# A change to a kernel

A Trainium2 kernel in raw Bass. Each change is traced through the code before it is run; then its result is given, and at the end why.

## The inputs

From the reference program:

~~~python
D_MODEL = 1024
BATCH = 1
SEQ = 1024
DEPTH = 2
N_MIXERS = 2
PLE_DIM = 256
CONV_DIM = D_MODEL
CONV_WIDTH = 31
HEAD_DIM = 64
HEADS_PER_GROUP = 8
DILATION_GROUPS = ((128, 1), (512, 4), (2048, 16))
N_GROUPS = len(DILATION_GROUPS)
QKV_DIM = N_GROUPS * HEADS_PER_GROUP * HEAD_DIM
ATTN_OUT_DIM = HEADS_PER_GROUP * HEAD_DIM
BLOCK = 128
ROPE_THETA = 500000.0
ROT_DIM = HEAD_DIM // 4
EPS = 1e-6
NEG_INF = -1e30
N_CONV_LAYERS = (DEPTH + 1) // 2
N_ATTN_LAYERS = DEPTH // 2
OUT_SCALE = (2.0 * DEPTH) ** -0.5
PLE_SCALE = 0.5
DEPTH_2 = 1
GRID_W = 64
NA_HEADS = 8
NA_HEAD_DIM = 64
NA_WIDTH = NA_HEADS * NA_HEAD_DIM
NA_ROWS = 8
NA_COLS = 16
RET_HEADS = 4
RET_QK_DIM = 64
RET_V_DIM = 2 * RET_QK_DIM
RET_QK_WIDTH = RET_HEADS * RET_QK_DIM
RET_V_WIDTH = RET_HEADS * RET_V_DIM
RET_CHUNK = 128
ROPE_BASE = 10000.0
MIX_WIDTH = NA_WIDTH + RET_V_WIDTH
IN_WIDTH = 3 * NA_WIDTH + 2 * RET_QK_WIDTH + 2 * RET_V_WIDTH
D_FF = 4 * D_MODEL
NEG = -1e30
F32 = jnp.float32
def setup_inputs(seed=0):
    out = dict(first_inputs(seed))
    for name, value in second_inputs(seed + 1).items():
        if name != "x":
            out[name + "_2"] = value
    return out
def setup_inputs(seed=0):
    import zlib
    import numpy as np
    out = dict(_drawn_inputs(seed))
    spreads = {}
    factors = {'norm_g': 8.0,
     'conv_dw_b': 6.37,
     'conv_ln_g': 8.0,
     'conv_ln_b': 8.0,
     'attn_q_norm': 8.0,
     'attn_k_norm': 8.0,
     'ple_norm_g': 64.0,
     'na_rpb_2': 200.0,
     'ret_norm_gain_2': 51.17,
     'norm_mix_2': 10.303,
     'norm_mlp_2': 51.744,
     'norm_final_2': 19.182}
    for name, (base, spread) in spreads.items():
        noise = np.random.default_rng([zlib.crc32(name.encode()), seed]).standard_normal(out[name].shape)
        drawn = base * np.exp(spread * noise) if base else spread * noise
        out[name] = __import__('jax').numpy.asarray(drawn.astype(out[name].dtype))
    for name, factor in factors.items():
        out[name] = (out[name] * factor).astype(out[name].dtype)
    return out
~~~

## The kernel

This version passes the check below. Parts that the changes do not touch are left out, as marked.

~~~python
from collections import defaultdict
from contextlib import ExitStack, contextmanager
import concourse.bass as bass
from concourse import mybir
F32 = mybir.dt.float32
F32R = mybir.dt.float32r
I32 = mybir.dt.int32
ALU = mybir.AluOpType
ACT = mybir.ActivationFunctionType
AX = mybir.AxisListType
P = 128
D = 1024
T = 1024
KT = D // P
HALF = 512
PLE_K = 2
CONV_W = 31
PAD = CONV_W - 1
HD = 64
ROT_HALF = HD // 8
PAIRS = 4
GROUPS = 3
BLOCKS = T // P
GRID_W = 64
# ... lines 25 to 29 left out
SCALE = HD**-0.5
# ... lines 31 to 37 left out
POOL_TAPS = 11
# ... lines 39 to 52 left out
NA_KEYS = [(0, 4, False), (0, 4, False), (0, 5, True), (1, 5, True), (2, 5, True), (3, 5, True),
# ... lines 54 to 58 left out
class Tally:
# ... lines 60 to 63 left out
        self.ab = 0
    def now(self, name, back=0):
        at = self.base[name] - back
        for i, per in self.loops:
            at = i * per.get(name, 0) + at
        return at
    def next(self, name, n=1):
        self.base[name] += n
        return self.now(name)
    @contextmanager
    def loop(self, eng, count, **per):
        start = dict(self.base)
        with eng.Fori(0, count) as i:
            self.loops.append((i, per))
            yield i
            self.loops.pop()
        found = {k: v - start.get(k, 0) for k, v in self.base.items() if v != start.get(k, 0)}
        assert found == per, f"one pass raises {found}"
        for k, v in per.items():
            self.base[k] = start.get(k, 0) + count * v
class Region:
    def __init__(self, nc, *spans):
        self.nc, self.spans = nc, [list(s) for s in spans]
    def take(self, name, shape, dt=F32):
# ... lines 88 to 90 left out
        for span in self.spans:
            if span[1] - span[0] >= n:
                at = span[0]
# ... lines 94 to 97 left out
def build(nc, x, p, positions, vecs, dw, w, wp, rpb, decay, masks, na_masks, rot, mats, diffs, stats_dram, out,
          stop=99):
    with ExitStack() as ctx:
# ... lines 101 to 105 left out
        S = Semaphores()
# ... lines 107 to 116 left out
        HA = split_pair("HA", HA0, KT)
# ... lines 118 to 159 left out
        qT, kT, vT, q_in, k_in, cosT, sinT = (
# ... lines 161 to 167 left out
        mask = ra.take("mask", [P, 3 * P])
        st = ra.take("st", [P, GROUPS, BLOCKS, 2, 2])
# ... lines 170 to 173 left out
        sc = [at_q.take(f"sc{i}", [P, 2, 2 * P]) for i in range(2)]
# ... lines 175 to 201 left out
        AB = [ctx.enter_context(nc.psum_tensor(f"ps_{n}", [P, T], F32)) for n in "AB"]
# ... lines 203 to 205 left out
        UNITS = [(h, b) for h in range(2) for b in range(BLOCKS)]
# ... lines 207 to 227 left out
        def _(sp):
            n = Tally()
            def weight_pair(t):
                for q in range(2):
                    sp.wait_ge(S[f"w_ready{q}"], n.now(f"w_ready{q}"))
                    n.next(f"w_ready{q}")
                    sp.dma_start(w_raw[q][:, :, :], w[t + q]).then_inc(S[f"w_loaded{q}"], 16)
            for q in range(2):
                sp.sem_inc(S[f"w_ready{q}"], 1)
# ... lines 237 to 247 left out
            if stop == 2:
# ... lines 249 to 251 left out
                sp.wait_ge(S["stored"], 16 * PAIRS)
# ... lines 253 to 271 left out
        def _(pool):
# ... lines 273 to 275 left out
            def split_lo(q):
                pool.wait_ge(S["w_rounded"], n.next("w_rounded"))
                pool.tensor_tensor(w_lo[q][:, :, :], w_raw[q][:, :, :], w_hi[q][:, :, :].bitcast(F32),
                                   ALU.subtract).then_inc(S[f"w_ready{q}"], 1)
            def split_weights(q):
                pool.wait_ge(S[f"w_loaded{q}"], n.next(f"w_loaded{q}", 16))
                pool.wait_ge(S[f"lin_done{q}"], n.next(f"lin_done{q}"))
# ... lines 283 to 287 left out
            def add_taps(u, part, first=False):
                for j in range(ADD_ENDS[part], ADD_ENDS[part + 1]):
                    if j == 0:
                        pool.wait_ge(S["tap_product"], n.next("tap_product"))
                        if not first:
                            pool.wait_ge(S["y_ready"], n.now("y_ready"))
                            n.next("y_ready")
                    pool.wait_ge(S["tap_product"], n.next("tap_product"))
                    if j > 0:
                        pool.wait_ge(S["pool_tap"], n.now("pool_tap"))
                    pool.tensor_tensor(accp[u][:, :], (tap_out[0] if j == 0 else accp[u])[:, :],
                                       tap_out[(j + 1) % 2][:, :], ALU.add).then_inc(S["pool_tap"], 1)
# ... lines 300 to 322 left out
            with n.loop(pool, (N_USE - W_TILES["conv_in"]) // 2 - 1, w_loaded0=16, w_loaded1=16, lin_done0=1,
                        lin_done1=1, w_rounded=2):
# ... lines 325 to 331 left out
        def _(pe):
            n = Tally()
            def take_ab():
                b = n.ab
                n.ab ^= 1
                pe.wait_ge(S[f"ab_free{b}"], n.now(f"ab_free{b}"))
                n.next(f"ab_free{b}")
                return b
            def take_cd():
                b = n.cd
                n.cd ^= 1
                pe.wait_ge(S[f"cd_free{b}"], n.now(f"cd_free{b}"))
                n.next(f"cd_free{b}")
                return b
            def products(b, q, h, ks, w0=0, first=True, last=True):
                hi, lo = h
                for k in ks:
                    for step, (wt, act) in enumerate(((w_hi[q], hi), (w_hi[q], lo), (w_lo[q], hi))):
                        for c in range(2):
                            cols = slice(c * HALF, (c + 1) * HALF)
                            op = pe.matmul(AB[b][:, cols], wt[:, w0 + k, :], act[:, k, cols],
                                           start=(first and k == ks[0] and step == 0),
                                           stop=(last and k == ks[-1] and step == 2))
                return op
            def linear(q, h, pre=None):
                pe.wait_ge(S[f"w_ready{q}"], n.next(f"w_ready{q}"))
                b = take_ab()
                for k in range(KT):
                    if pre:
                        pre(k)
                    op = products(b, q, h, [k], first=(k == 0), last=(k == KT - 1))
                op.then_inc(S[f"lin_done{q}"], 1)
                return b
            def column_sums(src, m, b, first=True, last=True):
                for c in range(2):
                    cols = slice(c * HALF, (c + 1) * HALF)
                    op = pe.matmul(CD[b][:, cols], m[:, :], src[:, cols], start=first, stop=last)
# ... lines 369 to 372 left out
            def opening(q, h):
                split = n.base["h_ready"]
                linear(q, h, pre=lambda k: pe.wait_ge(S["h_ready"], split + k + 1))
                n.next("h_ready", KT)
                norm_stats()
            for b in range(2):
                pe.sem_inc(S[f"ab_free{b}"], 1)
            pe.wait_ge(S["ones_loaded"], 16)
            opening(0, HA)
            for t in range(1, 5):
                linear(t % 2, HA)
            with n.loop(pe, KT // 2 - 1, w_ready0=3, w_ready1=3, ab_free0=3, ab_free1=3):
                for t in range(6):
                    linear((t + 1) % 2, HA)
            linear(1, HA)
# ... lines 388 to 398 left out
            linear(0, HA, pre=z_ready)
            linear(1, HA)
            with n.loop(pe, KT // 2 - 1, w_ready0=1, w_ready1=1, ab_free0=1, ab_free1=1):
                for t in range(2):
                    linear(t, HA)
            def gated_side(h, p_sb):
                def side_tile(t):
                    pe.wait_ge(S[f"wp_loaded{t}"], n.next(f"wp_loaded{t}", 16))
                    b = take_ab()
                    for k in range(PLE_K):
                        for c in range(2):
                            cols = slice(c * HALF, (c + 1) * HALF)
                            op = pe.matmul(AB[b][:, cols], wp_sb[t][:, k, :], p_sb[k][:, cols],
                                           start=(k == 0), stop=(k == PLE_K - 1))
                    op.then_inc(S["side_done"], 1)
                opening(0, h)
# ... lines 415 to 417 left out
                linear(1, h)
                side_tile(1)
                with n.loop(pe, KT // 2 - 1, w_ready0=1, w_ready1=1, ab_free0=2, ab_free1=2, wp_loaded0=16,
                            wp_loaded1=16):
                    for t in range(2):
                        linear(t, h)
# ... lines 424 to 429 left out
            def scores(u, keys, q, k):
                h, bq = UNITS[u]
                k0, nk = keys(bq)
                b = take_ab()
                rows = slice(HD * h, HD * h + HD)
                for c in range(0, nk, 4):
                    cn = min(4, nk - c)
                    op = pe.matmul(AB[b][:, c * P:(c + cn) * P], q[rows, bq * P:(bq + 1) * P],
                                   k[rows, (k0 + c) * P:(k0 + c + cn) * P], start=True, stop=True)
# ... lines 439 to 444 left out
            def values(u, b, keys, t, v):
                h, bq = UNITS[u]
                k0, nk = keys(bq)
                pe.wait_ge(S["turned_copied"], n.next("turned_copied"))
                for c in range(nk):
                    op = pe.matmul(CD[b][:, OC:T], t[u % 2][:, c * P:(c + 1) * P],
                                   v[:, k0 + c, HD * h:HD * h + HD], start=(c == 0), stop=(c == nk - 1))
                op.then_inc(S["unit_done"], 1)
            def attention(keys, q, k, v_t, s, t, v):
                slots = {}
                for u in range(len(UNITS) + 2):
                    if u < len(UNITS):
                        scores(u, keys, q, k)
                    if u == 1:
                        turn(lambda c: v_t[:, c * P:(c + 1) * P], BLOCKS)[1].then_inc(S["v_turned"], 1)
                    if 1 <= u <= len(UNITS):
                        pe.wait_ge(S["probs_ready"], n.next("probs_ready"))
                        _, nk = keys(UNITS[u - 1][1])
                        slots[u - 1], op = turn(lambda c: s[(u - 1) % 2][:, c * P:(c + 1) * P], nk)
# ... lines 464 to 478 stand in the diff
                        turn(lambda c: vT[:, c * P:(c + 1) * P], BLOCKS)[1].then_inc(S["v_turned"], 1)
                    if 1 <= u <= BLOCKS:
                        pe.wait_ge(S["probs_ready"], n.next("probs_ready"))
                        nk, s = attn_keys(g, u - 1)[1], sc[(u - 1) % 2]
                        slots[u - 1], op = turn(lambda c: s[:, c // nk, c % nk * P:(c % nk + 1) * P], 2 * nk)
                        op.then_inc(S["turned"], 1)
                    if u >= 2:
                        k0, nk, _ = attn_keys(g, u - 2)
                        pe.wait_ge(S["turned_copied"], n.next("turned_copied"))
                        for h in range(2):
                            for c in range(nk):
                                at = (h * nk + c) * P
                                op = pe.matmul(CD[slots[u - 2]][:, T - P + HD * h:T - P + HD * h + HD],
                                               pt[u % 2][:, at:at + P], V[:, k0 + c, HD * h:HD * h + HD],
                                               start=(c == 0), stop=(c == nk - 1))
                        op.then_inc(S["unit_done"], 1)
            def head_squares(name):
                pe.wait_ge(S[name + "_sq"], n.next(name + "_sq"))
                column_sums(tmp, head_ones, take_cd()).then_inc(S[name + "_sum"], 1)
            def linear_around(q, at, middle):
                pe.wait_ge(S[f"w_ready{q}"], n.next(f"w_ready{q}"))
                b = take_ab()
# ... lines 501 to 511 stand in the diff
                pe.wait_ge(S["O_scaled"], n.next("O_scaled"))
                b = take_cd()
                for c in range(2):
                    half = CD[b][:, c * HALF:(c + 1) * HALF]
                    todo = [(0, 4 * c + i, half[:, i * P:(i + 1) * P], ident[:, :]) for i in range(4)]
                    todo += [(1, 2 * r + c, half.rearrange("p (t r) -> p r t", r=4)[:, r, :], ident[:, :])
                             for r in range(4)]
                    todo += [(2, r // 2, half.rearrange("p (t r) -> p r t", r=16)[:, r, :],
                              ident[:, (r % 2) * HD + c * 32:(r % 2) * HD + c * 32 + 32]) for r in range(16)]
                    for i, (g, blk, dst, sel) in enumerate(todo):
                        op = pe.matmul(dst, O[:, g, blk, :], sel, start=(i == 0), stop=(i == len(todo) - 1),
                                       skip_group_check=True)
# ... lines 524 to 541 stand in the diff
            pair(last=True)
            if stop < 3:
                return
            def ys_ready(k):
                pe.wait_ge(S["ys_ready"], k + 1)
            def out_half(t, half, pre=None):
                if half == 0:
                    pe.wait_ge(S[f"w_ready{t}"], n.next(f"w_ready{t}"))
                b = take_ab()
                for k in range(PAIRS):
                    if pre:
                        pre(k)
                    op = products(b, t, YS, [k], w0=half * PAIRS, first=(k == 0), last=(k == PAIRS - 1))
                op.then_inc(S["half_done"] if half == 0 else S[f"lin_done{t}"], 1)
# ... lines 556 to 562 left out
            gated_side(HA, p_b)
# ... lines 564 to 567 left out
            with n.loop(pe, PAIRS // 2, w_ready0=3, w_ready1=3, ab_free0=19, ab_free1=19, cd_free0=18, cd_free1=18,
# ... lines 569 to 573 left out
                for t in range(2):
                    linear(t, HB)
                    linear(t ^ 1, HB)
                    if t == 1:
                        turn_out()
                    linear(t, HB)
                    attention(lambda bq: NA_KEYS[bq][:2], nqT, nkT, nvT, nsc, npt, nV)
                turn_out()
            with n.loop(pe, RET_HEADS // 2, w_ready0=3, w_ready1=3, ab_free0=11, ab_free1=11, cd_free0=5, cd_free1=5,
                        rqk_ready=1, r_sq_ready=2):
                def evacuated(b):
                    pe.wait_ge(S[f"ab_free{b}"], n.now(f"ab_free{b}"))
                bq = linear(0, HB)
                bk = linear(1, HB)
# ... lines 588 to 591 left out
                bv = linear(0, HB)
                linear(1, HB)
# ... lines 594 to 596 left out
                v_copied = n.now(f"cd_free{turned}")
                pe.wait_ge(S["rqk_ready"], n.next("rqk_ready"))
                for h in range(2):
                    rows = slice(HD * h, HD * h + HD)
                    slots = []
                    for jt in range(BLOCKS + 1):
                        if jt < BLOCKS:
                            b = take_ab()
                            slots.append(b)
                            for c in range(2):
                                cols = slice(c * HALF, (c + 1) * HALF)
                                op = pe.matmul(AB[b][:, cols], rkT[rows, jt * P:(jt + 1) * P], rqT[rows, cols],
# ... lines 609 to 613 left out
                        if jt >= 1:
                            evacuated(slots[jt - 1])
                            for c in range(2):
                                cols = slice(c * HALF, (c + 1) * HALF)
# ... lines 618 to 620 left out
                    if h == 0:
                        bv = linear(0, HB)
                    pe.wait_ge(S[f"cd_free{out_b}"], n.now(f"cd_free{out_b}"))
                    column_sums(r_m1, ones, take_cd()).then_inc(S["r_sum"], 1)
                    if h == 0:
                        linear(1, HB)
# ... lines 627 to 629 left out
                        v_copied = n.now(f"cd_free{turned}")
# ... lines 631 to 636 left out
            linear(0, HB, pre=mix_ready)
            linear(1, HB)
            with n.loop(pe, KT // 2 - 1, w_ready0=1, w_ready1=1, ab_free0=1, ab_free1=1):
                for t in range(2):
                    linear(t, HB)
            if stop < 6:
                return
            def down():
                def u_ready(k):
                    pe.wait_ge(S["u_ready"], n.next("u_ready"))
                linear(0, HB, pre=u_ready)
                for t in range(1, KT):
                    linear(t % 2, HB)
            opening(0, HA)
            for t in range(1, KT):
                linear(t % 2, HA)
            down()
            with n.loop(pe, FF_CHUNKS - 1, w_ready0=8, w_ready1=8, ab_free0=8, ab_free1=8, u_ready=KT):
                for t in range(KT):
                    linear(t % 2, HA)
# ... lines 657 to 659 left out
        def _(act):
# ... lines 661 to 664 left out
            def after(name):
                act.wait_ge(S[name], n.next(name))
            def pass_ab(count=1):
                for _ in range(count):
                    n.next(f"ab_free{n.ab}")
                    n.ab ^= 1
            def after_ab():
                b = n.ab
                n.ab ^= 1
                act.wait_ge(S[f"ab_free{b}"], n.next(f"ab_free{b}"))
# ... lines 675 to 679 left out
            def inverse_root(dst, b, scale, done):
                act.activation(dst, CD[b][:, :], ACT.Ln, scale=scale, bias=eps[:, :]).then_inc(S[f"cd_free{b}"], 1)
                act.wait_ge(S[f"cd_free{b}"], n.now(f"cd_free{b}"))
# ... lines 683 to 687 left out
            def absorb(gain, hi, xs):
                settle()
                act.activation(hi, xs, ACT.Identity, scale=gain).then_inc(S["hi_ready"], 1)
                act.wait_ge(S["ssum_added"], n.now("ssum_added"))
# ... lines 692 to 694 left out
            def round_weights(q, first=False):
                act.wait_ge(S[f"w_loaded{q}"], n.next(f"w_loaded{q}", 16))
                if not first:
                    act.wait_ge(S[f"lin_done{q}"], n.next(f"lin_done{q}"))
# ... lines 699 to 702 left out
            for k in range(KT):
                act.wait_ge(S[f"x_loaded{k}"], 16)
                absorb(col("norm0", k), HA[0][:, k, :], X[:, k, :])
                if k in (1, 3):
                    round_weights(k // 2, first=True)
# ... lines 708 to 711 left out
            def tap_products(u, c, part):
                if part == 0:
                    act.wait_ge(S["glu_ready"], n.next("glu_ready"))
                    act.wait_ge(S["tap_product"], n.now("tap_product"))
# ... lines 716 to 719 left out
                for j in range(TAP_ENDS[part], TAP_ENDS[part + 1]):
                    at = CONV_W - POOL_TAPS + j
                    if j != 1:
                        sums = 0 if j == 0 else max(j - 2, 1)
                        act.wait_ge(S["pool_tap"], n.now("pool_tap") + sums)
                    act.activation(tap_out[j % 2][:, :], ypad[u][:, at:at + T], ACT.Identity,
                                   scale=act_dw[:, at:at + 1]).then_inc(S["tap_product"], 1)
# ... lines 727 to 729 left out
            def sigmoid():
                pass_ab()
                after_ab()
                act.activation(sig[:, :], sig[:, :], ACT.Sigmoid).then_inc(S["sig_ready"], 1)
            def gate(c):
                after_ab()
# ... lines 736 to 751 left out
            with n.loop(act, KT // 2 - 1, ab_free0=3, ab_free1=3, w_loaded0=48, w_loaded1=48, lin_done0=3,
                        lin_done1=3, glu_ready=2, act_dw_ready=2, pool_tap=2 * (POOL_TAPS - 1),
# ... lines 754 to 774 left out
            for k in range(KT + 1):
# ... lines 776 to 779 left out
                if k >= 1:
                    after("ln_gated")
                    act.copy(HA[0][:, k - 1, :], Y[:, k - 1, :]).then_inc(S["z_hi"], 1)
            def absorb_sum(name, h):
                with n.loop(act, KT // 2, ab_free0=1, ab_free1=1, ssum_added=2) as i:
                    for t in range(2):
                        after_ab()
                        absorb(dcol(name, i * 2 + t), h[0][:, i * 2 + t, :], X[:, i * 2 + t, :])
            absorb_sum("ple0", HB)
            def gated_side(layer, name, h, p_sb):
# ... lines 790 to 794 left out
                def side_pass(i, last):
                    for t in range(2):
                        m = i * 2 + t
                        after_ab()
# ... lines 799 to 802 left out
                        if not last:
                            act.dma_start(wp_sb[t][:, :, :], wp[layer, m + 2]).then_inc(S[f"wp_loaded{t}"], 16)
                with n.loop(act, KT // 2 - 1, ab_free0=2, ab_free1=2, x_new=2, ssum_added=2) as i:
# ... lines 806 to 809 left out
            gated_side(0, "norm1", HA, p_a)
# ... lines 811 to 815 left out
            act.dma_start(mask[:, :], masks).then_inc(S["mask_loaded"], 16)
            def attention(keys, s, t, v, stats):
                def probabilities(u):
                    h, bq = UNITS[u]
                    nk = keys(bq)[1]
                    after_ab()
                    act.activation(s[u % 2][:, 0:nk * P], s[u % 2][:, 0:nk * P], ACT.Exp, scale=-1.0,
# ... lines 823 to 828 left out
                for u in range(len(UNITS)):
                    nk = keys(UNITS[u][1])[1]
                    after("turned")
                    b, _ = next_cd()
                    if u >= 2:
                        after("unit_done")
                    act.copy(t[u % 2][:, 0:nk * P], CD[b][:, 0:nk * P]).then_inc(S["turned_copied"], 1)
                    if u + 2 < len(UNITS):
                        probabilities(u + 2)
                after("unit_done")
                after("unit_done")
# ... lines 840 to 846 stand in the diff
                                            accum_out=st[:, g, u, h, 1:2])
                    op.then_inc(S["probs_ready"], 1)
                probabilities(0)
                probabilities(1)
                after("v_turned")
                b, free = next_cd()
                act.copy(V[:, :, :].rearrange("p b d -> p (b d)"), CD[b][:, :]).then_inc(free, 1)
                for u in range(BLOCKS):
                    nk = attn_keys(g, u)[1]
                    after("turned")
                    b, _ = next_cd()
                    if u >= 2:
                        after("unit_done")
                    act.copy(pt[u % 2][:, 0:2 * nk * P], CD[b][:, 0:2 * nk * P]).then_inc(S["turned_copied"], 1)
                    if u + 2 < BLOCKS:
                        probabilities(u + 2)
                after("unit_done")
                after("unit_done")
# ... lines 865 to 868 left out
            def roots(between=None):
                for name, src, root, dst in (("q", q_in, q_root, qT), ("k", k_in, k_root, kT)):
                    after_ab()
# ... lines 872 to 875 left out
                    for at in (0, HD):
                        for d, e in ((0, ROT_HALF), (ROT_HALF, 0)):
                            act.dma_start(dst[at + d:at + d + ROT_HALF, :], src[at + e:at + e + ROT_HALF, :]) \
# ... lines 879 to 881 left out
                    inverse_root(root[:, :], b, 1.0 / HD, name + "_root_ready")
# ... lines 883 to 885 left out
            def pair(j, last):
                def load_stats(g):
                    act.wait_ge(S["stats_stored"], n.now("stats_stored"))
                    for own in range(GROUPS):
# ... lines 890 to 892 left out
                for g in range(GROUPS):
# ... lines 894 to 896 left out
                    dilated(g)
                    act.wait_ge(S["probs_ready"], n.next("probs_ready", BLOCKS))
                    for src, dst in stats_moves(st[:, g], g, g):
                        act.dma_start(dst, src).then_inc(S["stats_stored"], 16)
                        n.next("stats_stored", 16)
                load_stats(GROUPS - 1)
                after_ab()
                settle()
                act.activation(y_at[:, j, :], y_at[:, j, :], ACT.Silu).then_inc(S["gate_silu"], 1)
                after("shift_ready")
                act.activation(cw[:, 0, :], cw[:, 0, :], ACT.Exp).then_inc(S["share_ready"], 1)
                if not last:
# ... lines 909 to 916 stand in the diff
            pair(PAIRS - 1, last=True)
            if stop < 3:
                return
            b = n.cd ^ 1
            act.wait_ge(S[f"cd_free{b}"], n.now(f"cd_free{b}"))
            for k in range(PAIRS):
                act.copy(YS[0][:, k, :], y_at[:, k, :]).then_inc(S["ys_hi"], 1)
            absorb_sum("ple1", HA)
# ... lines 925 to 929 left out
            def load_bias(pair):
                for h in range(2):
                    for d0, count, at in ((1, NA_ALL, 0), (3, NA_INNER, NA_ALL)):
                        for par in (1, 0):
# ... lines 934 to 936 left out
                            act.dma_start(bias[h][par * GRID_W:(par + 1) * GRID_W, at:at + count, :], src) \
                                .then_inc(S["bias_loaded"], 16)
            n.next("combined", PAIRS)
            with n.loop(act, PAIRS // 2, ab_free0=19, ab_free1=19, cd_free0=18, cd_free1=18, v_turned=2,
# ... lines 941 to 954 left out
            act.wait_ge(free, n.now(f"cd_free{b}"))
# ... lines 956 to 963 left out
            with n.loop(act, RET_HEADS // 2, ab_free0=11, ab_free1=11, cd_free0=5, cd_free1=5, v_turned=2,
# ... lines 965 to 967 left out
                def gate(h):
                    pass_ab()
                    after_ab()
                    g = mix[:, i * 2 + h + PAIRS, :]
# ... lines 972 to 980 left out
                def head_out():
# ... lines 982 to 984 left out
                    act.activation(r_m1[:, :], CD[b][:, :], ACT.Identity, scale=SCALE).then_inc(free, 1)
                def squares():
                    b, free = next_cd()
                    act.wait_ge(free, n.now(f"cd_free{b}"))
# ... lines 989 to 1012 left out
            for k in range(KT):
                if k >= PAIRS:
                    act.wait_ge(S["r_out"], k - PAIRS + 1)
                act.copy(HB[0][:, k, :], mix[:, k, :]).then_inc(S["mix_hi"], 1)
            absorb_sum("mlp", HA)
# ... lines 1018 to 1020 left out
            def up():
                for t in range(KT):
                    after_ab()
                    act.wait_ge(S["u_ready"], n.now("u_ready"))
# ... lines 1025 to 1028 left out
            with n.loop(act, FF_CHUNKS - 1, ab_free0=8, ab_free1=8, u_sq=KT, u_ready=KT):
# ... lines 1030 to 1032 left out
            act.wait_ge(S["u_ready"], n.now("u_ready"))
            for k in range(KT):
                after_ab()
# ... lines 1036 to 1044 left out
        def _(dve):
            n = Tally()
            def after(name, count=1):
                dve.wait_ge(S[name], n.next(name, count))
            def next_ab():
                b = n.ab
                n.ab ^= 1
                n.next(f"ab_free{b}")
                return b, S[f"ab_free{b}"]
# ... lines 1054 to 1064 left out
            def absorb(gain, h, k, xs):
# ... lines 1066 to 1069 left out
                dve.wait_ge(S["ssum_added"], n.now("ssum_added"))
                dve.tensor_tensor(ssum[:, :], ssum[:, :], sq[:, :], ALU.add).then_inc(S["ssum_added"], 1)
# ... lines 1072 to 1096 left out
            def taps(u, c, part):
                for j in range(ENDS[part], ENDS[part + 1]):
                    tap, win = dw_col(c, j), ypad[u][:, j:j + T]
                    acc = (Y[:, c, :], acc1[:, :])[j % 2]
                    dve.wait_ge(S["dve_tap"], n.now("dve_tap", 1))
                    if j == 0:
                        op = dve.tensor_scalar(acc, win, tap, dcol("dw_b", c), ALU.mult, ALU.add)
                    elif j == 1:
                        op = dve.tensor_scalar(acc, win, tap, None, ALU.mult)
                    else:
                        op = dve.scalar_tensor_tensor(acc, win, tap, acc, ALU.mult, ALU.add)
                    op.then_inc(S["dve_tap"], 1)
                    n.next("dve_tap")
                if part == 2:
                    dve.wait_ge(S["dve_tap"], n.now("dve_tap"))
                    dve.tensor_tensor(Y[:, c, :], Y[:, c, :], acc1[:, :], ALU.add).then_inc(S["dve_tap"], 1)
                    dve.wait_ge(S["dve_tap"], n.next("dve_tap"))
            def add_others(u, c):
                after("pool_tap", POOL_TAPS - 1)
                dve.tensor_tensor(Y[:, c, :], Y[:, c, :], accp[u][:, :], ALU.add).then_inc(S["y_ready"], 1)
                dve.wait_ge(S["y_ready"], n.next("y_ready"))
            def gated_values(u, q, between=lambda: None):
                b = evacuate(ypad[u][:, PAD:], q)
                dve.wait_ge(S[f"ab_free{b}"], n.now(f"ab_free{b}"))
# ... lines 1121 to 1127 left out
            def conv_pass(c, u, first=False):
                taps(u ^ 1, c - 1, 0)
                if not first:
                    after("tap_product", POOL_TAPS)
                def between():
                    if not first:
# ... lines 1134 to 1143 left out
            conv_pass(1, 1, first=True)
            with n.loop(dve, KT // 2 - 1, ab_free0=3, ab_free1=3, lin_done0=3, lin_done1=3, sig_ready=2, glu_ready=2,
# ... lines 1146 to 1156 left out
            dve.wait_ge(free, n.now(f"cd_free{b}"))
# ... lines 1158 to 1171 left out
            def absorb_sum(name, h, halves=False):
                clear_sum()
                per = dict(half_done=1, lin_done0=1) if halves else dict(lin_done0=1, lin_done1=1)
                def one(m, done):
                    after(done)
                    b, free = next_ab()
                    dve.tensor_tensor(X[:, m, :], X[:, m, :], AB[b][:, :], ALU.add).then_inc(free, 1)
                    dve.wait_ge(free, n.now(f"ab_free{b}"))
                    absorb(dcol(name, m), h, m, X[:, m, :])
                if halves:
                    for m in range(KT):
                        one(m, "half_done" if m % 2 == 0 else f"lin_done{(m // 2) % 2}")
                else:
                    with n.loop(dve, KT // 2, ab_free0=1, ab_free1=1, hi_ready=2, sq_ready=2, ssum_added=2,
                                **per) as i:
                        for t in range(2):
                            one(i * 2 + t, f"lin_done{t}")
            absorb_sum("ple0", HB)
            def gated_side(name, h):
# ... lines 1191 to 1193 left out
                with n.loop(dve, KT // 2, ab_free0=2, ab_free1=2, hi_ready=2, sq_ready=2, ssum_added=2, lin_done0=1,
                            lin_done1=1, side_gate=2, side_done=2, x_new=2) as i:
                    for t in range(2):
# ... lines 1197 to 1200 left out
                        b, free = next_ab()
                        dve.tensor_tensor(ta[:, :], AB[b][:, :], ta[:, :], ALU.mult).then_inc(free, 1)
                        dve.wait_ge(free, n.now(f"ab_free{b}"))
                        dve.tensor_tensor(X[:, m, :], X[:, m, :], ta[:, :], ALU.add).then_inc(S["x_new"], 1)
# ... lines 1205 to 1208 left out
            gated_side("norm1", HA)
# ... lines 1210 to 1213 left out
            def attention(keys, s, bias_of, out_of, stats):
                def softmax_input(u):
                    h, bq = UNITS[u]
                    nk = keys(bq)[1]
# ... lines 1218 to 1220 left out
                    b, free = next_ab()
                    settle()
                    dve.tensor_tensor_reduce(s[u % 2][:, 0:nk * P], AB[b][:, 0:nk * P], bias_of(h, bq), -SCALE,
                                             3e38, ALU.add, ALU.min, stats(h, bq, 0)).then_inc(free, 1)
                softmax_input(0)
                softmax_input(1)
                next_cd()
                for u in range(len(UNITS)):
                    if u + 2 < len(UNITS):
                        softmax_input(u + 2)
                    after("unit_done")
                    b, free = next_cd()
# ... lines 1233 to 1250 stand in the diff
                for u in range(BLOCKS):
                    if u + 2 < BLOCKS:
                        softmax_input(u + 2)
                    after("unit_done")
                    b, free = next_cd()
                    dve.tensor_copy(O[:, g, u, :], CD[b][:, T - P:T]).then_inc(free, 1)
                after("turned", 2)
            def rope(name, src, root, dst, g):
# ... lines 1259 to 1262 left out
                step(dve.tensor_tensor(src[:, :], src[:, :], dst[:, :], ALU.add))
# ... lines 1264 to 1266 left out
            def angles():
# ... lines 1268 to 1270 left out
                step(dve.tensor_scalar(turns[:, :], turn_of[:, :], INV_TWO_PI, ROUND, ALU.mult, ALU.add))
                step(dve.tensor_scalar(turns[:, :], turns[:, :], ROUND, None, ALU.subtract))
                for part in TWO_PI_PARTS:
                    step(dve.scalar_tensor_tensor(turn_of[:, :], turns[:, :], -part, turn_of[:, :], ALU.mult, ALU.add))
                dve.tensor_scalar(turn_of[:, :], turn_of[:, :], PI, -PI, ALU.min, ALU.max).then_inc(S["angle_ready"], 1)
            def rotary_tables():
                after("half_sin")
                step(dve.tensor_tensor(cosT[:, :], cosT[:, :], cosT[:, :], ALU.mult))
                step(dve.tensor_scalar(cosT[:, :], cosT[:, :], -2.0, 1.0, ALU.mult, ALU.add))
                after("sin_ready")
                dve.wait_ge(S["mask_loaded"], 16)
            def qkv(q, g, first=False):
                evacuate(q_in[:, :], q)
                if first:
                    angles()
                evacuate(k_in[:, :], q ^ 1)
                if first:
                    rotary_tables()
                step(rope("q", q_in, q_root, qT, g))
                rope("k", k_in, k_root, kT, g).then_inc(S["qk_ready"], 1)
                after(f"lin_done{q}")
                b, free = next_ab()
                dve.tensor_tensor(grouped(g, vT), by_residue(g, AB[b]), by_residue(g, rstd), ALU.mult) \
                    .then_inc(free, 1)
            def pair(j, last):
                for g in range(GROUPS):
                    if g > 0:
                        qkv(g % 2, g)
                    dilated(g)
# ... lines 1300 to 1302 left out
                least = cw[:, 1, 0:48].rearrange("p (l b) -> p l b", l=GROUPS)
                e = cw[:, 0, :].rearrange("p (l g b) -> p l g b", l=GROUPS, g=GROUPS)
                ed = cw[:, 2, :].rearrange("p (l g b) -> p l g b", l=GROUPS, g=GROUPS)
                step(dve.tensor_reduce(least, neg.rearrange("p l g b -> p l b g"), AX.X, ALU.min))
                for l in range(GROUPS):
                    op = dve.tensor_tensor(e[:, l], least[:, l].unsqueeze(1).to_broadcast([P, GROUPS, 16]),
                                           neg[:, l], ALU.subtract)
                    if l < GROUPS - 1:
# ... lines 1311 to 1313 left out
                for l in range(GROUPS):
                    step(dve.tensor_tensor(ed[:, l], e[:, l], den[:, l], ALU.mult))
                step(dve.tensor_reduce(least, ed.rearrange("p l g b -> p l b g"), AX.X, ALU.add))
                step(dve.reciprocal(least, least))
                for l in range(GROUPS):
                    step(dve.tensor_tensor(least[:, l], least[:, l], e[:, l, l], ALU.mult))
                for l in range(GROUPS):
                    o = O[:, l].rearrange("p b (h d) -> p (b h) d", h=2)
                    op = dve.tensor_tensor(o, o, least[:, l].unsqueeze(2).to_broadcast([P, 16, HD]), ALU.mult)
                    if l < GROUPS - 1:
                        step(op)
                op.then_inc(S["O_scaled"], 1)
                if not last:
                    qkv(0, 0)
                after("combined")
                after("gate_silu")
                b, free = next_cd()
                dve.tensor_tensor(y_at[:, j, :], CD[b][:, :], y_at[:, j, :], ALU.mult).then_inc(free, 1)
                dve.wait_ge(free, n.now(f"cd_free{b}"))
# ... lines 1333 to 1339 stand in the diff
            pair(PAIRS - 1, last=True)
            if stop < 3:
                dve.memset(ssum[:,0:1], 0.0).then_inc(S["dbg"],1)
                return
            for k in range(PAIRS):
                dve.wait_ge(S["ys_hi"], k + 1)
                dve.tensor_tensor(YS[1][:, k, :], y_at[:, k, :], YS[0][:, k, :].bitcast(F32),
                                  ALU.subtract).then_inc(S["ys_ready"], 1)
            absorb_sum("ple1", HA, halves=True)
# ... lines 1349 to 1354 left out
            with n.loop(dve, PAIRS // 2, ab_free0=19, ab_free1=19, cd_free0=18, cd_free1=18, lin_done0=3, lin_done1=3,
                        bias_loaded=256, dve_step=6, scores_done=32, turned=32, unit_done=32):
                q = 0
                for _ in range(2):
# ... lines 1359 to 1361 left out
                    for h in range(2):
                        step(dve.scalar_tensor_tensor(bias[h][:, :, :], bias[h][:, :, :], 1.0 / SCALE,
                                                      na_mask[:, :, :], ALU.mult, ALU.add))
                    evacuate(nvT[:, :], q)
                    q ^= 1
                    def bias_of(h, bq):
                        k0, nk, inner = NA_KEYS[bq]
                        r0 = NA_ALL if inner else 2 * (k0 - bq) + 6
                        return bias[h][:, r0:r0 + 2 * nk, :].rearrange("p r c -> p (r c)")
                    attention(lambda bq: NA_KEYS[bq][:2], nsc, bias_of, lambda h, bq: nO[:, bq, h, :],
                              lambda h, bq, w: nst[:, h, w, bq:bq + 1])
                    for b in range(2):
                        dve.wait_ge(S[f"cd_free{b}"], n.now(f"cd_free{b}"))
                    step(dve.reciprocal(nst[:, :, 1, :], nst[:, :, 1, :]))
                    scale = nst[:, :, 1, :].rearrange("p h b -> p b h").unsqueeze(3)
                    dve.tensor_tensor(nO[:, :, :, :], nO[:, :, :, :], scale.to_broadcast([P, BLOCKS, 2, HD]),
                                      ALU.mult).then_inc(S["nO_scaled"], 1)
                    next_cd()
            for b in range(2):
                dve.wait_ge(S[f"cd_free{b}"], n.now(f"cd_free{b}"))
# ... lines 1382 to 1384 left out
            with n.loop(dve, RET_HEADS // 2, ab_free0=11, ab_free1=11, cd_free0=5, cd_free1=5, lin_done0=3,
                        lin_done1=3, rq_swapped=1, rk_swapped=1, dve_step=9, diffs_loaded=32, decay_ready=2,
# ... lines 1387 to 1389 left out
                for name, t in (("rq_swapped", rqT), ("rk_swapped", rkT)):
# ... lines 1391 to 1394 left out
                    dve.wait_ge(free, n.now(f"cd_free{b}"))
                    op = dve.tensor_tensor(t[:, :], t[:, :], r_m1[:, :], ALU.add)
# ... lines 1397 to 1406 left out
                def less_mean():
                    after("r_sum")
                    b, free = next_cd()
                    dve.scalar_tensor_tensor(r_m1[:, :], CD[b][:, :], -1.0 / P, r_m1[:, :], ALU.mult,
                                             ALU.add).then_inc(free, 1)
                def finish(h):
# ... lines 1413 to 1415 left out
                    gate = mix[:, i * 2 + h + PAIRS, :]
# ... lines 1417 to 1419 left out
                def decayed(h):
                    after("decay_ready")
                    for jt in range(BLOCKS):
# ... lines 1423 to 1425 left out
                        b, free = next_ab()
                        at = (BLOCKS - 1 - jt) * P
                        dve.tensor_tensor(sd[:, jt % 2, :], AB[b][:, :], decay_t[:, at:at + T],
# ... lines 1429 to 1435 left out
                evacuate(mix[:, i * 2 + PAIRS, :], 1)
# ... lines 1437 to 1441 left out
                evacuate(mix[:, i * 2 + 1 + PAIRS, :], 1)
# ... lines 1443 to 1454 left out
            absorb_sum("mlp", HA)
# ... lines 1456 to 1459 left out
            def up():
                for t in range(KT):
                    after(f"lin_done{t % 2}")
                    b, free = next_ab()
                    dve.scalar_tensor_tensor(ta[:, :], AB[b][:, :], 0.0, rstd[:, :], ALU.max,
# ... lines 1465 to 1468 left out
            def down(t):
                after(f"lin_done{t % 2}")
                b, free = next_ab()
                dve.tensor_tensor(X[:, t, :], X[:, t, :], AB[b][:, :], ALU.add).then_inc(free, 1)
            with n.loop(dve, FF_CHUNKS - 1, ab_free0=8, ab_free1=8, lin_done0=8, lin_done1=8, u_hi=KT):
# ... lines 1474 to 1478 left out
            for t in range(KT + 1):
                if t < KT:
                    down(t)
                if t >= 1:
                    after("sq_ready")
                    dve.wait_ge(S["ssum_added"], n.now("ssum_added"))
                    dve.tensor_tensor(ssum[:, :], ssum[:, :], (sq, ta)[(t - 1) % 2][:, :],
                                      ALU.add).then_inc(S["ssum_added"], 1)
# ... lines 1487 to 1492 left out
def _tables():
# ... lines 1494 to 1500 left out
    row, c = i // GRID_W, i % GRID_W
    first = np.clip(c - 8, 0, GRID_W - 16)
    k = np.arange(GRID_W)
    seen = (k[None, :] >= first[:, None]) & (k[None, :] < first[:, None] + 16)
    rows = np.arange(-4, 6)
# ... lines 1506 to 1591 left out
~~~

## The check

Each version is built for the chip and then run in the instruction-level simulator with its race detector on. The run must end, and the outputs must be finite and agree with the reference within bounds. A version can fail by a data race, a semaphore race, a deadlock, NaN or inf, wrong values, a read of memory that it has not written, or a refusal by the build. The simulator fills memory that was never written with NaN and refuses most reads of bytes that still belong to an earlier tile.

## Change 1, to the kernel above

~~~diff
--- before.py
+++ after.py
@@ -464,15 +464,23 @@
                         op.then_inc(S["turned"], 1)
                     if u >= 2:
                         values(u - 2, slots[u - 2], keys, t, v)
-            def dilated(g):
+            def dilated(g, q):
                 slots = {}
+                pe.wait_ge(S[f"w_ready{q}"], n.next(f"w_ready{q}"))
+                tile = take_ab()
+                other = tile ^ 1
                 for u in range(BLOCKS + 2):
                     if u < BLOCKS:
+                        op = products(tile, q, HA, [u], first=(u == 0), last=(u == KT - 1))
+                        if u == KT - 1:
+                            op.then_inc(S[f"lin_done{q}"], 1)
+                        if u == 0:
+                            pe.wait_ge(S["qk_ready"], n.next("qk_ready"))
+                            pe.wait_ge(S[f"ab_free{other}"], n.now(f"ab_free{other}"))
                         k0, nk, _ = attn_keys(g, u)
-                        b = take_ab()
                         for h in range(2):
-                            rows = slice(HD * h, HD * h + HD)
-                            op = pe.matmul(AB[b][:, h * HALF:h * HALF + nk * P], qT[rows, u * P:(u + 1) * P],
+                            rows, at = slice(HD * h, HD * h + HD), (u % 2) * HALF + h * nk * P
+                            op = pe.matmul(AB[other][:, at:at + nk * P], qT[rows, u * P:(u + 1) * P],
                                            kT[rows, k0 * P:(k0 + nk) * P], start=True, stop=True)
                         op.then_inc(S["scores_done"], 1)
                     if u == 1:
@@ -501,11 +509,7 @@
                 products(b, q, HA, range(at), last=False)
                 middle()
                 products(b, q, HA, range(at, KT), first=False).then_inc(S[f"lin_done{q}"], 1)
-            def qkv(q, first=False):
-                if first:
-                    opening(q, HA)
-                else:
-                    linear(q, HA)
+            def kv(q):
                 linear_around(q ^ 1, KT // 2, lambda: head_squares("q"))
                 linear_around(q, 3, lambda: head_squares("k"))
             def combine():
@@ -524,18 +528,18 @@
                 op.then_inc(S["combined"], 1)
             def pair(last):
                 for g in range(GROUPS):
-                    if g > 0:
-                        qkv(g % 2)
-                    pe.wait_ge(S["qk_ready"], n.next("qk_ready"))
-                    dilated(g)
-                linear(1, HA)
+                    dilated(g, (g + 1) % 2)
+                    if g < GROUPS - 1:
+                        kv((g + 1) % 2)
                 if not last:
-                    qkv(0)
+                    linear(0, HA)
+                    kv(0)
                 combine()
             for name in ("head_ones_loaded", "perm_loaded", "ident_loaded"):
                 pe.wait_ge(S[name], 16)
-            qkv(0, first=True)
-            with n.loop(pe, PAIRS - 1, w_ready0=5, w_ready1=5, ab_free0=17, ab_free1=17, cd_free0=17, cd_free1=17,
+            opening(0, HA)
+            kv(0)
+            with n.loop(pe, PAIRS - 1, w_ready0=5, w_ready1=5, ab_free0=5, ab_free1=5, cd_free0=17, cd_free1=17,
                         q_sq=3, k_sq=3, qk_ready=3, probs_ready=24, turned_copied=24,
                         O_scaled=1):
                 pair(last=False)
@@ -840,7 +844,7 @@
             def dilated(g):
                 def probabilities(u):
                     nk = attn_keys(g, u)[1]
-                    after_ab()
+                    after("scores_out")
                     for h in range(2):
                         s = sc[u % 2][:, h, 0:nk * P]
                         op = act.activation(s, s, ACT.Exp, scale=-1.0, bias=st[:, g, u, h, 0:1],
@@ -909,8 +913,8 @@
                     roots()
                 next_cd()
             roots(sines)
-            with n.loop(act, PAIRS - 1, ab_free0=17, ab_free1=17, cd_free0=17, cd_free1=17, q_sum=3, k_sum=3,
-                        q_gained=3, k_gained=3,
+            with n.loop(act, PAIRS - 1, ab_free0=5, ab_free1=5, cd_free0=17, cd_free1=17, q_sum=3, k_sum=3,
+                        q_gained=3, k_gained=3, scores_out=24,
                         v_turned=3, turned=24, unit_done=24, probs_ready=24, stats_stored=80, stats_seen=240,
                         shift_ready=1) as j:
                 pair(j, last=False)
@@ -1233,18 +1237,19 @@
                     dve.tensor_copy(out_of(*UNITS[u]), CD[b][:, OC:T]).then_inc(free, 1)
                 after("turned", 2)
             def dilated(g):
+                other = n.ab ^ 1
                 def softmax_input(u):
                     _, nk, m = attn_keys(g, u)
                     after("scores_done")
                     if u >= 2:
                         after("turned")
-                    b, free = next_ab()
                     settle()
                     for h in range(2):
-                        op = dve.tensor_tensor_reduce(sc[u % 2][:, h, 0:nk * P],
-                                                      AB[b][:, h * HALF:h * HALF + nk * P], mask[:, m:m + nk * P],
-                                                      -SCALE, 3e38, ALU.add, ALU.min, st[:, g, u, h, 0:1])
-                    op.then_inc(free, 1)
+                        at = (u % 2) * HALF + h * nk * P
+                        op = dve.tensor_tensor_reduce(sc[u % 2][:, h, 0:nk * P], AB[other][:, at:at + nk * P],
+                                                      mask[:, m:m + nk * P], -SCALE, 3e38, ALU.add, ALU.min,
+                                                      st[:, g, u, h, 0:1])
+                    op.then_inc(S["scores_out"], 1)
                 softmax_input(0)
                 softmax_input(1)
                 next_cd()
@@ -1333,7 +1338,7 @@
             for dst in (qT, kT):
                 step(dve.memset(dst[:, :], 0.0))
             qkv(0, 0, first=True)
-            with n.loop(dve, PAIRS - 1, ab_free0=17, ab_free1=17, cd_free0=17, cd_free1=17, lin_done0=5, lin_done1=5,
+            with n.loop(dve, PAIRS - 1, ab_free0=5, ab_free1=5, cd_free0=17, cd_free1=17, lin_done0=5, lin_done1=5,
                         q_swapped=192, k_swapped=192, q_root_ready=3, k_root_ready=3, dve_step=34, scores_done=24,
                         turned=24, unit_done=24, stats_seen=240, share_ready=1, gate_silu=1, combined=1) as j:
                 pair(j, last=False)
~~~

### Trace

1. Hunks, in order.
 - PE `dilated(g, q)`: takes one AB tile for the projection `products(tile, q, HA, [u], ...)`. It puts all scores in `other = tile ^ 1`, at `(u % 2) * HALF + h * nk * P`; `qk_ready` moves inside.
 - PE `qkv` becomes `kv(q)`, keeping the two `linear_around` calls.
 - PE `pair` and its loop: reordered; ab_free 17 becomes 5.
 - ACT `dilated`: `after_ab()` becomes `after("scores_out")`; the loop gets ab_free 5 and scores_out=24.
 - DVE `dilated`: reads `AB[other]` at the new columns and raises `scores_out` in place of `ab_free`.
 - DVE loop: ab_free 5.

2. Weight order. The old sequence of q per pair was (after the opening triple 0,1,0) 1,0,1 / 0,1,0 / 1 / 0,1,0. New: `dilated(0,1)` uses 1 and `kv(1)` uses 0,1. `dilated(1,0)` uses 0 and `kv(0)` uses 1,0. `dilated(2,1)` uses 1, then `linear(0)` and `kv(0)` give 0,1,0. The order is identical, with five of each, so w_ready0=5 and w_ready1=5 stand. `kv` runs three times, so q_sq=3 and k_sq=3; `qk_ready` is 3.

3. AB parity. Let the first opening take X. Then `kv(0)` takes X^1 and X, so the next is X^1.
 - PE: dilated 0 takes tile X^1 (other X), then kv X, X^1. Dilated 1 takes X (other X^1), then kv X^1, X. Dilated 2 takes X^1 (other X). Then linear X, kv X^1, X. Ten takes, five per bank pair, and the next is again X^1, so the hardware loop repeats cleanly.
 - DVE: after evacuating q, k, v from X, X^1, X, its `n.ab` is X^1 and `other = n.ab ^ 1` is X, which matches. It takes nothing in `dilated`, and `qkv(1,1)` then evacuates X^1, the PE tile. The same holds at g=1.
 - Old total 10 + 24 = 34, or 17 each; minus 24 is 10, or 5 each. In the last pair, 7 takes replace 31, both odd, so later code meets the same parity. ACT drops the same even 8 per group.

4. First scores: may PE write `other` while DVE still reads v from it? PE runs `pe.wait_ge(S[f"ab_free{other}"], n.now(f"ab_free{other}"))`. After a take, `now` is the value reached by that take's release, as `evacuated(b)` uses it. The release is DVE's vT write, `.then_inc(free, 1)`. So the wait covers both banks of `other`, and it also orders vT before the turn at u == 1.

5. Reuse of a score bank. Unit 0 goes to bank 0 of `other`, unit 1 to bank 1, unit 2 to bank 0 again, with no `take_ab`. What stops unit 2 from overwriting unit 0 before DVE has read it? At iteration 1 PE runs `pe.wait_ge(S["probs_ready"], n.next("probs_ready"))` for unit 0. ACT raises that after `after("scores_out")` for unit 0, which follows DVE's second reduce. Middle: unit 5 is preceded by iteration 4's wait for unit 3, the same bank. Last: unit 7 by unit 5. DVE reading unit u while PE writes u+1 means different banks.

6. Leaving the tile. `kv` next does `take_ab` on X, whose ab_free has not risen for the scores, so that wait passes at once. Could unit 7's scores still be under read? Iteration u = 8 waits for `probs_ready` of unit 7, which follows `scores_out` 8. PE passes that before `kv` or `linear(0)`.

7. Shapes. `sc` is `[P, 2, 2 * P]`, so nk is at most 2. The two heads end at 2*2*128 = 512 columns, one bank, and u odd ends at 1024. No matmul crosses a bank. The h = 1 `start=True` clears the bits of h = 0 in that bank, but each score is a single matmul and the data remain. The projection accumulates in the other tile, so its bits are not cleared by any score, turn (CD) or value (CD).

8. Projection flags. KT = BLOCKS = 8: start at u == 0, step 0, and stop at u == 7, step 2. `lin_done` goes on the last matmul of u == 7, before `op` is reassigned to a score. DVE's `after(lin_done)` for the next q, or for the gate, still meets one increment in the same order.

9. The two heads on PE. Head 0 contracts partitions 0 to 63 and head 1 partitions 64 to 127, back to back. Both used to land in different banks (`h * HALF`); now both land in one bank. The Trainium skill, under PSUM, says different row tiles may not access one bank at the same time and that two such writes raise a collision on the chip. It also says matmuls start and end in program order, but tiles of different row groups overlap. No wait separates head 0 from head 1. On silicon this is a real hazard. Whether the simulator's detector sees two writes of one engine, to disjoint columns, as a conflict is not settled by the printed lines. This stays open.

10. Deadlock. PE needs `w_ready1` before the scores of group 0. That weight follows `lin_done1` from `kv(0)`, already raised, via SP and pool; the rest of their bodies is left out. DVE's `softmax_input(u+2)` needs scores u+2, which need `probs_ready` u and `turned_copied` u-1; ACT supplies both without waiting for u+2. The `qk_ready` chain needs `head_squares`, issued in `kv` before. No cycle appears.

11. Tallies. ACT counts `scores_out` 8 × 3 = 24 per pass, as stated. DVE only raises it and never tallies it. `scores_out` has one raiser and one waiter, so no two increments compete. `settle` still precedes the reduces, and dve_step=34 is unchanged.

12. `sc` reuse: DVE keeps `after("turned")` for u >= 2, which follows ACT's exponent and PE's reads. `HA` is read as before, only earlier in the stream. DVE operands stay one PSUM input plus an SBUF mask.

13. Weighing. The ordering, parity and counts all close. The riskiest new access is the rewrite of a score bank without `ab_free`, closed by the `probs_ready` wait one iteration earlier. The remaining doubt is the shared bank of the two row tiles, which would show as a bank conflict if it is modelled. A pass is the likelier forecast, with B behind it.

Verdict before the run: it passes the check (chance of passing: 71 in 100).

### Result

The version failed with a data race.

~~~text
PsumBankConflict: PSUM bank conflict (core 0): PE WRITE(ps_A) and the earlier PE WRITE(ps_A) both use PSUM bank 0, partitions 0-31, and nothing orders them: the earlier instruction is PE instruction #2145 and engine PE is only synchronized with PE instructions through #2138. PSUM collision: two Tensor Engine matmuls from different row tiles (stationary operands at SBUF partitions 0 and 64, tiling mode 64x128) write the same PSUM bank quadrant (partitions 0-127 and 0-127) without ordering. The PE array runs different row tiles of one tiling mode concurrently; on trn2 this is NRT error 1004 (PSUM_COLLISION) at 4 or more fp32 columns per matmul and silently wrong sums at 1-2 columns.
Prior Instruction I-1886 :  PE Matmult wait:S[ab_free0]>=R[PE_tmp_1883] out=[dt.float32@ps_A_set:[[1024, 128], [1, 128]]] in=[dt.float32@kT_85_set:[[1024, 64], [1, 128]], dt.float32@qT_84_set:[[1024, 64], [1, 128]]] start_tensor_calc=True stop_tensor_calc=True tile_size=(64, 128) tile_position=(0, 0) 
Current Instruction I-1887 :  PE Matmult out=[dt.float32@ps_A_set+128:[[1024, 128], [1, 128]]] in=[dt.float32@kT_85_set+65536:[[1024, 64], [1, 128]], dt.float32@qT_84_set+65536:[[1024, 64], [1, 128]]] start_tensor_calc=True stop_tensor_calc=True tile_size=(64, 128) tile_position=(64, 0)  update:S[scores_done]++1
~~~

## Trying a fix

Step 9 found this fault: I-1886 and I-1887 are heads 0 and 1, row tiles 0 and 64, writing `ps_A` at columns 0 and 128 of bank 0. Head 1 needs a wait on head 0's completion; splitting banks by head would instead put unit u+1 beside DVE's reads.

~~~diff
--- before.py
+++ after.py
@@ -482,5 +482,8 @@
                             rows, at = slice(HD * h, HD * h + HD), (u % 2) * HALF + h * nk * P
                             op = pe.matmul(AB[other][:, at:at + nk * P], qT[rows, u * P:(u + 1) * P],
-                                           kT[rows, k0 * P:(k0 + nk) * P], start=True, stop=True)
+                                            kT[rows, k0 * P:(k0 + nk) * P], start=True, stop=True)
+                            if h == 0:
+                                op.then_inc(S["head_scored"], 1)
+                                pe.wait_ge(S["head_scored"], n.next("head_scored"))
                         op.then_inc(S["scores_done"], 1)
                     if u == 1:
@@ -541,5 +544,5 @@
             kv(0)
             with n.loop(pe, PAIRS - 1, w_ready0=5, w_ready1=5, ab_free0=5, ab_free1=5, cd_free0=17, cd_free1=17,
-                        q_sq=3, k_sq=3, qk_ready=3, probs_ready=24, turned_copied=24,
+                        q_sq=3, k_sq=3, qk_ready=3, probs_ready=24, turned_copied=24, head_scored=24,
                         O_scaled=1):
                 pair(last=False)
~~~

Head 1 now starts only after head 0's matmul has completed. Head 0 of unit u+2 already follows head 1 of unit u through `probs_ready`. The new tally is 8 units times 3 groups, 24 a pass, and PE alone raises and awaits it, so no cycle arises. `Semaphores` likely creates names on demand, as `scores_out` suggests. The remaining doubt is a later fault that the early stop hid; a pass is likelier. Chance of passing: 80 in 100.

The patched version passed the check.

The pass confirms that one wait between the two heads cures the collision without undoing the change; it does not show the result on a chip, where the patched version was not run. The added wait gives up the two row tiles' overlap within a unit. That `Semaphores` creates names on demand was a guess at left-out lines.

## Why change 1 failed

By the Trainium skill's PSUM page, collisions go by bank and quadrant, not by address, and two TensorE writes from different row tiles of one tiling mode into one bank and quadrant need an order that issue order alone does not give. Before the change, `h * HALF` gave each head its own bank. A chip would be harmed: the page records a hardware error for such writes at four or more columns, and `nk * P` is at least 128.

The trace in hindsight. Step 9 found the pair and then left it undecided: "Whether the simulator's detector sees two writes of one engine, to disjoint columns, as a conflict is not settled by the printed lines. This stays open." Step 13 then wrote that "The ordering, parity and counts all close", which is false of the ordering of that pair, and discounted the pair as something that would show only "if it is modelled". The rule that step 9 itself took from the Trainium skill's PSUM page excuses neither disjoint columns nor a single issuing engine, and the check fails a version for a data race. A hazard called real, with no wait against it, should have decided the forecast.

Step 7 noted that both heads fit in one bank and tested only bank crossing and `start=True`, so it passed over the same fault. The patched version leaves the waits, parity and counts of steps 2 to 6 and 11 as they were, and they hold up on recount.

To carry over. When a change moves matmul outputs in PSUM, or the row tiles that write them, check the stationary operands' start partitions for each pair of matmuls that now share a bank and a quadrant: different row tiles of one tiling mode can collide even at disjoint columns, unless a wait, direct or through another engine, or an explicit drain orders the later after the earlier has completed.
